# Reordering of the retention/attention turns' tail on VectorE and ScalarE: head statistics and gating, first two output-projection operand splits, and a Sqrt table warm-up

A Trainium2 kernel in raw Bass, reviewed for correctness before it was run.

## The reference

~~~python
import jax, jax.numpy as jnp
from jax import lax
import numpy as np
D_MODEL = 2048
BATCH = 1
SEQ = 256
DEPTH = 1
GRID_W = 64
MIX_WIDTH = D_MODEL
NA_WIDTH = D_MODEL // 4
NA_HEAD_DIM = 64
NA_HEADS = NA_WIDTH // NA_HEAD_DIM
NA_WIN_ROWS = 8
NA_WIN_COLS = 16
RW_WIDTH = 3 * D_MODEL // 8
RW_HEAD_DIM = 64
RW_HEADS = RW_WIDTH // RW_HEAD_DIM
DECAY_LORA = 64
ICLR_LORA = 64
GATE_LORA = 128
RET_WIDTH = MIX_WIDTH - NA_WIDTH - RW_WIDTH
RET_HEAD_DIM = 128
RET_HEADS = RET_WIDTH // RET_HEAD_DIM
RET_CHUNK = 128
NA_IN_COLS = 3 * NA_WIDTH
RW_IN_COLS = 3 * RW_WIDTH + 2 * DECAY_LORA + 2 * ICLR_LORA + GATE_LORA
RET_IN_COLS = 4 * RET_WIDTH
IN_COLS = NA_IN_COLS + RW_IN_COLS + RET_IN_COLS
D_FF = 4 * D_MODEL
NORM_EPS = 1e-6
LNX_EPS = 64e-5
kernel_name = 'hybrid_natten_rwkv7_retention_encoder'
def rms_norm(x, g):
    xf = x.astype(jnp.float32)
    y = xf * lax.rsqrt(jnp.mean(xf * xf, axis=-1, keepdims=True) + NORM_EPS)
    return (y * g.astype(jnp.float32)).astype(x.dtype)
def split_heads(u, n_heads):
    return u.reshape(*u.shape[:-1], n_heads, u.shape[-1] // n_heads)
def neighbourhood_attention(q, k, v, rpb):
    b, t, h, d = q.shape
    rows = t // GRID_W
    kh = min(NA_WIN_ROWS, rows)
    kw = NA_WIN_COLS
    scale = d ** -0.5
    qg = jnp.moveaxis(q.reshape(b, rows, GRID_W, h, d), 1, 0)
    kg = k.reshape(b, rows, GRID_W, h, d)
    vg = v.reshape(b, rows, GRID_W, h, d)
    row_ids = jnp.arange(rows)
    row_start = jnp.clip(row_ids - kh // 2, 0, rows - kh)
    cols = jnp.arange(GRID_W)
    col_idx = jnp.clip(cols - kw // 2, 0, GRID_W - kw)[:, None] + jnp.arange(kw)[None, :]
    col_bias = rpb[:, :, col_idx - cols[:, None] + (NA_WIN_COLS - 1)]
    def row_block(args):
        q_row, i, s = args
        k_nb = lax.dynamic_slice_in_dim(kg, s, kh, axis=1)[:, :, col_idx]
        v_nb = lax.dynamic_slice_in_dim(vg, s, kh, axis=1)[:, :, col_idx]
        sc = jnp.einsum('bqhd,brqchd->bhqrc', q_row, k_nb).astype(jnp.float32) * scale
        row_off = s + jnp.arange(kh) - i + (NA_WIN_ROWS - 1)
        bias = jnp.transpose(col_bias[:, row_off], (0, 2, 1, 3))
        sc = sc + bias.astype(jnp.float32)[None]
        p = jax.nn.softmax(sc.reshape(b, h, GRID_W, kh * kw), axis=-1)
        p = p.reshape(b, h, GRID_W, kh, kw).astype(v.dtype)
        return jnp.einsum('bhqrc,brqchd->bqhd', p, v_nb)
    out = lax.map(row_block, (qg, row_ids, row_start))
    return jnp.moveaxis(out, 0, 1).reshape(b, t, h * d)
def token_shift(z, mu_prev, mu_next):
    z_prev = jnp.pad(z[:, :-1], ((0, 0), (1, 0), (0, 0)))
    z_next = jnp.pad(z[:, 1:], ((0, 0), (0, 1), (0, 0)))
    return z + mu_prev * (z_prev - z) + mu_next * (z_next - z)
def dir_stack(fwd, bwd):
    return jnp.moveaxis(jnp.stack([fwd, jnp.flip(bwd, axis=1)], axis=0), 2, 0)
def rwkv7_step(state, inp):
    r, w, k, v, a, bb = inp
    sa = jnp.einsum('dbhvk,dbhk->dbhv', state, a)
    state = state * w[..., None, :] + sa[..., :, None] * bb[..., None, :] + v[..., :, None] * k[..., None, :]
    return state, jnp.einsum('dbhvk,dbhk->dbhv', state, r)
def rwkv7_mixer(z, mu_prev, mu_next, w0, w2, a0, a2, k_k, k_a, r_k, g2, lnx_g, lnx_b):
    f32 = jnp.float32
    bsz, t, _ = z.shape
    z = token_shift(z, mu_prev, mu_next)
    o1 = 3 * RW_WIDTH + 2 * DECAY_LORA
    r, k, v, wd, ad, gd = jnp.split(z, [RW_WIDTH, 2 * RW_WIDTH, 3 * RW_WIDTH, o1, o1 + 2 * ICLR_LORA], axis=-1)
    wd = wd.reshape(bsz, t, 2, DECAY_LORA)
    ad = ad.reshape(bsz, t, 2, ICLR_LORA)
    w = (w0 + jnp.einsum('btdr,drc->btdc', jnp.tanh(wd), w2)).astype(f32)
    decay = jnp.exp(-jnp.exp(-jax.nn.softplus(-w) - 0.5))
    a = jax.nn.sigmoid((a0 + jnp.einsum('btdr,drc->btdc', ad, a2)).astype(f32))
    g = jax.nn.sigmoid(gd) @ g2
    r32, k32, v32 = r.astype(f32), k.astype(f32), v.astype(f32)
    kk = split_heads(k32 * k_k, RW_HEADS)
    kk = kk / jnp.maximum(jnp.sqrt(jnp.sum(kk * kk, axis=-1, keepdims=True)), 1e-12)
    kd = split_heads(k32[:, :, None] * (1.0 + (a - 1.0) * k_a), RW_HEADS)
    b_vec = kk[:, :, None] * split_heads(a, RW_HEADS)
    dec_h = split_heads(decay, RW_HEADS)
    rh = split_heads(r32, RW_HEADS)
    vh = split_heads(v32, RW_HEADS)
    xs = (dir_stack(rh, rh), dir_stack(dec_h[:, :, 0], dec_h[:, :, 1]),
          dir_stack(kd[:, :, 0], kd[:, :, 1]), dir_stack(vh, vh),
          dir_stack(-kk, -kk), dir_stack(b_vec[:, :, 0], b_vec[:, :, 1]))
    state0 = jnp.zeros((2, bsz, RW_HEADS, RW_HEAD_DIM, RW_HEAD_DIM), f32)
    _, ys = lax.scan(rwkv7_step, state0, xs)
    y = jnp.moveaxis(ys[:, 0] + jnp.flip(ys[:, 1], axis=0), 0, 1)
    mu = jnp.mean(y, axis=-1, keepdims=True)
    var = jnp.mean(jnp.square(y - mu), axis=-1, keepdims=True)
    y = ((y - mu) * lax.rsqrt(var + LNX_EPS)).reshape(bsz, t, RW_WIDTH) * lnx_g + lnx_b
    bonus = jnp.sum(rh[:, :, None] * kd * r_k, axis=-1, keepdims=True) * vh[:, :, None]
    y = y + jnp.sum(bonus, axis=2).reshape(bsz, t, RW_WIDTH)
    return (y * g).astype(z.dtype)
def rotary_interleaved(x, ang):
    x2 = x.astype(jnp.float32).reshape(*x.shape[:-1], x.shape[-1] // 2, 2)
    c = jnp.cos(ang)[None, :, None, :]
    s = jnp.sin(ang)[None, :, None, :]
    x0, x1 = x2[..., 0], x2[..., 1]
    return jnp.stack([x0 * c - x1 * s, x0 * s + x1 * c], axis=-1).reshape(x.shape)
def retention_mixer(q, k, v, g):
    f32 = jnp.float32
    bsz, t, _ = q.shape
    n_chunks = t // RET_CHUNK
    d = RET_HEAD_DIM
    q, k, v, g = (split_heads(u, RET_HEADS) for u in (q, k, v, g))
    theta = 1.0 / (10000.0 ** jnp.linspace(0.0, 1.0, d // 2, dtype=f32))
    ang = jnp.arange(t, dtype=f32)[:, None] * theta[None, :]
    q = rotary_interleaved(q, ang)
    k = rotary_interleaved(k, ang) * (d ** -0.5)
    v = v.astype(f32)
    log_gamma = jnp.log(1.0 - 2.0 ** (-5.0 - jnp.arange(RET_HEADS, dtype=f32)))
    shape = (bsz, n_chunks, RET_CHUNK, RET_HEADS, d)
    qc, kc, vc = q.reshape(shape), k.reshape(shape), v.reshape(shape)
    idx = jnp.arange(RET_CHUNK, dtype=f32)
    dist = jnp.abs(idx[:, None] - idx[None, :])
    d_mask = jnp.exp(dist[None] * log_gamma[:, None, None])
    sc = jnp.einsum('bcnhk,bcmhk->bchnm', qc, kc) * d_mask
    intra = jnp.einsum('bchnm,bcmhv->bcnhv', sc, vc)
    key_dec_f = jnp.exp((RET_CHUNK - 1 - idx)[:, None] * log_gamma)[..., None]
    key_dec_b = jnp.exp(idx[:, None] * log_gamma)[..., None]
    s_f = jnp.einsum('bcmhk,bcmhv->bchkv', kc * key_dec_f, vc)
    s_b = jnp.einsum('bcmhk,bcmhv->bchkv', kc * key_dec_b, vc)
    chunk_dec = jnp.exp(RET_CHUNK * log_gamma)[:, None, None]
    def chunk_step(carry, s_c):
        return carry * chunk_dec + s_c, carry
    xs = jnp.moveaxis(jnp.stack([s_f, jnp.flip(s_b, axis=1)], axis=0), 2, 0)
    _, prev = lax.scan(chunk_step, jnp.zeros(xs.shape[1:], f32), xs)
    r_f = jnp.moveaxis(prev[:, 0], 0, 1)
    r_b = jnp.moveaxis(jnp.flip(prev[:, 1], axis=0), 0, 1)
    q_dec_f = jnp.exp((idx + 1.0)[:, None] * log_gamma)[..., None]
    q_dec_b = jnp.exp((RET_CHUNK - idx)[:, None] * log_gamma)[..., None]
    cross = (jnp.einsum('bcnhk,bchkv->bcnhv', qc * q_dec_f, r_f)
             + jnp.einsum('bcnhk,bchkv->bcnhv', qc * q_dec_b, r_b))
    o = (intra + cross).reshape(bsz, t, RET_HEADS, d)
    o = o * lax.rsqrt(jnp.mean(o * o, axis=-1, keepdims=True) + NORM_EPS)
    return (o * jax.nn.silu(g.astype(f32))).reshape(bsz, t, RET_WIDTH).astype(g.dtype)
def setup_inputs(seed: int = 0) -> dict:
    key = jax.random.key(seed)
    ks = jax.random.split(key, 24)
    f32 = jnp.float32
    def nrm(k, shape, scale):
        return jax.random.normal(k, shape, f32) * scale
    def gain(k, shape, base=1.0):
        return base + 0.05 * jax.random.normal(k, shape, f32)
    return {
        'x': nrm(ks[0], (BATCH, SEQ, D_MODEL), 1.0),
        'pre_mix_g': gain(ks[1], (DEPTH, D_MODEL)),
        'w_in': nrm(ks[2], (DEPTH, D_MODEL, IN_COLS), D_MODEL ** -0.5),
        'na_rpb': nrm(ks[3], (DEPTH, NA_HEADS, 2 * NA_WIN_ROWS - 1, 2 * NA_WIN_COLS - 1), 0.5),
        'rw_mu_prev': jax.random.uniform(ks[4], (DEPTH, RW_IN_COLS), f32, 0.0, 0.5),
        'rw_mu_next': jax.random.uniform(ks[5], (DEPTH, RW_IN_COLS), f32, 0.0, 0.5),
        'rw_w0': jax.random.uniform(ks[6], (DEPTH, 2, RW_WIDTH), f32, -4.0, 1.0),
        'rw_w2': nrm(ks[7], (DEPTH, 2, DECAY_LORA, RW_WIDTH), 0.5 * DECAY_LORA ** -0.5),
        'rw_a0': nrm(ks[8], (DEPTH, 2, RW_WIDTH), 0.5),
        'rw_a2': nrm(ks[9], (DEPTH, 2, ICLR_LORA, RW_WIDTH), 0.5 * ICLR_LORA ** -0.5),
        'rw_k_k': gain(ks[10], (DEPTH, RW_WIDTH), 0.85),
        'rw_k_a': gain(ks[11], (DEPTH, RW_WIDTH), 1.0),
        'rw_r_k': nrm(ks[12], (DEPTH, RW_HEADS, RW_HEAD_DIM), 0.1),
        'rw_g2': nrm(ks[13], (DEPTH, GATE_LORA, RW_WIDTH), GATE_LORA ** -0.5),
        'rw_lnx_g': gain(ks[14], (DEPTH, RW_WIDTH)),
        'rw_lnx_b': nrm(ks[15], (DEPTH, RW_WIDTH), 0.02),
        'w_out': nrm(ks[16], (DEPTH, MIX_WIDTH, D_MODEL), MIX_WIDTH ** -0.5),
        'post_mix_g': gain(ks[17], (DEPTH, D_MODEL)),
        'pre_mlp_g': gain(ks[18], (DEPTH, D_MODEL)),
        'w_up': nrm(ks[19], (DEPTH, D_MODEL, D_FF), D_MODEL ** -0.5),
        'w_down': nrm(ks[20], (DEPTH, D_FF, D_MODEL), D_FF ** -0.5),
        'post_mlp_g': gain(ks[21], (DEPTH, D_MODEL)),
    }
def reference(x, pre_mix_g, w_in, na_rpb, rw_mu_prev, rw_mu_next, rw_w0, rw_w2, rw_a0, rw_a2,
              rw_k_k, rw_k_a, rw_r_k, rw_g2, rw_lnx_g, rw_lnx_b, w_out, post_mix_g, pre_mlp_g,
              w_up, w_down, post_mlp_g):
    bsz, t, _ = x.shape
    for l in range(DEPTH):
        h = rms_norm(x, pre_mix_g[l])
        z = h @ w_in[l]
        za, zb, zc = jnp.split(z, [NA_IN_COLS, NA_IN_COLS + RW_IN_COLS], axis=-1)
        qa, ka, va = (split_heads(u, NA_HEADS) for u in jnp.split(za, 3, axis=-1))
        ya = neighbourhood_attention(qa, ka, va, na_rpb[l])
        yb = rwkv7_mixer(zb, rw_mu_prev[l], rw_mu_next[l], rw_w0[l], rw_w2[l], rw_a0[l], rw_a2[l],
                         rw_k_k[l], rw_k_a[l], rw_r_k[l], rw_g2[l], rw_lnx_g[l], rw_lnx_b[l])
        qc, kc, vc, gc = jnp.split(zc, 4, axis=-1)
        yc = retention_mixer(qc, kc, vc, gc)
        y = jnp.concatenate([ya, yb, yc], axis=-1) @ w_out[l]
        x = x + rms_norm(y, post_mix_g[l])
        h = rms_norm(x, pre_mlp_g[l])
        u = jnp.square(jax.nn.relu(h @ w_up[l])) @ w_down[l]
        x = x + rms_norm(u, post_mlp_g[l])
    return x
_drawn_inputs = setup_inputs
def setup_inputs(seed=0):
    import zlib
    import numpy as np
    out = dict(_drawn_inputs(seed))
    spreads = {}
    factors = {'rw_w2': 2.84, 'rw_k_k': 4.04, 'rw_lnx_b': 5.356}
    for name, (base, spread) in spreads.items():
        noise = np.random.default_rng([zlib.crc32(name.encode()), seed]).standard_normal(out[name].shape)
        drawn = base * np.exp(spread * noise) if base else spread * noise
        out[name] = __import__('jax').numpy.asarray(drawn.astype(out[name].dtype))
    for name, factor in factors.items():
        out[name] = (out[name] * factor).astype(out[name].dtype)
    return out
~~~

## The kernel before

This version passed the check below.

Parts that the change does not touch are left out, as marked.

~~~python
from contextlib import ExitStack
import math
import numpy as np
import concourse.bass as bass
from concourse import mybir
ALU = mybir.AluOpType
ACT = mybir.ActivationFunctionType
F32 = mybir.dt.float32
F32R = mybir.dt.float32r
AX_X = mybir.AxisListType.X
P = 128
T = 256
TT = T // P
D = 2048
KT = D // P
NA_W, RW_W, RET_W = D // 4, 3 * D // 8, 3 * D // 8
NA_HEADS, NA_HD = NA_W // 64, 64
GRID_W, ROWS, WIN = 64, T // 64, 16
NA_T, RW_CT, RET_CT = 3 * NA_W // P, RW_W // P, RET_W // P
RW_T = 3 * RW_CT + 3
RET_T = 4 * RET_CT
NR_T = NA_T + RET_T
W_IN_T = NR_T + RW_T
FF = 4 * D
FF_T = FF // P
C = 64
NC = T // C
LEVELS = [2, 4, 8, 16, 32]
EPS, LNX_EPS = 1e-6, 64e-5
DECAY = math.exp(-0.5)
HALF = 1024
HALF_KT = KT // 2
RAW = 4
SPLIT = 3
HELD = 3
U_RING = 4
OUT_H = 2 * W_IN_T
UP_H = OUT_H + 2 * KT
DOWN_H = UP_H + 2 * FF_T
END_H = DOWN_H + 2 * FF_T
WD, AD, GD = 3 * RW_CT, 3 * RW_CT + 1, 3 * RW_CT + 2
R_, K_, V_ = (lambda n: n), (lambda n: RW_CT + n), (lambda n: 2 * RW_CT + n)
RW_ORDER = [WD, AD, R_(0), K_(0), V_(0), V_(1), R_(1), K_(1), R_(2), K_(2), V_(2), V_(3), R_(3), K_(3), R_(4), K_(4),
            V_(4), V_(5), R_(5), K_(5), GD]
RW_GROUPS, NR_GROUPS, UP_GROUPS = (RW_T + 1) // 2, NR_T // 2, FF_T // 2
GROUPS = RW_GROUPS + NR_GROUPS
GROUP_OF = {ct: n // 2 for n, ct in enumerate(RW_ORDER)}
# ... lines 48 to 57 left out
DEPTHS = KT * W_IN_T
DENSE_STEP, DENSE_GAPS = 8, 2 * RW_T
KEY_GAPS = 4
TURN_GAPS, TAIL_GAPS = KEY_GAPS + 2 * len(LEVELS), 3 * NC
TAIL_DEPTHS, LAST_DEPTHS = 4 * TAIL_GAPS, 24
ATTEND_GAPS, RETAIN_GAPS = 4, 2
MIX_GAPS = 1 + NA_T // 3 * ATTEND_GAPS + (RET_CT - NA_T // 3) * RETAIN_GAPS
MIX_DEPTHS = 19 * KT // 2
# ... lines 66 to 76 left out
DONE = depths_before()
SPARE = 12
def reached(g):
    return max(DONE[g], DONE[g + 1] - SPARE)
HI_LAG, LO_LAG, DRAIN_LAG, SHIFT_LAG = 2, 5, 2, 6
VEC = {}
# ... lines 83 to 87 left out
VEC_N = _at
# ... lines 89 to 94 left out
CST, CST_N = offsets(("ident", P), ("ones", P), ("bm", 4 * P), ("off", (len(LEVELS) + 1) * C), ("eye", C), ("keep", T))
LATE, LATE_N = offsets(("flip", P), ("win", GRID_W), ("cos", T), ("sin", T))
# ... lines 97 to 138 left out
def layer(nc, x, pre_mix_g, w_in, na_rpb, rw_mu_prev, rw_mu_next, rw_w0, rw_w2, rw_a0, rw_a2, rw_k_k, rw_k_a,
          rw_r_k, rw_g2, rw_lnx_g, rw_lnx_b, w_out, post_mix_g, pre_mlp_g, w_up, w_down, post_mlp_g,
          cst_d, late_d, decay_d, out):
    with ExitStack() as ctx:
        def sb(name, shape, dt=F32):
            return ctx.enter_context(nc.sbuf_tensor(name, shape, dt))
        def sem(name):
            return ctx.enter_context(nc.semaphore(name))
# ... lines 147 to 155 left out
        ARENA = 32896
        LATER = ARENA - 2 * (2 * HELD - 2) * HALF
        arena = sb("arena", [P, LATER])
        with nc.sbuf_tensor("arena_later", [P, ARENA - LATER], F32) as arena_later:
# ... lines 160 to 162 left out
        psum = ctx.enter_context(nc.psum_tensor("psum", [P, 8, 512], F32))
        bank = [psum[:, b] for b in range(8)]
        LORA_BANK = [2, 4]
        scores = psum[:, 2:4].rearrange("p e (t k) -> p e t k", t=TT)
        ONT_BANK = [2, 3, 7]
# ... lines 168 to 192 left out
        MAIN_T = (X1 - NR_MAIN) // T
# ... lines 194 to 222 left out
        ZPAD_TILE = (X1 - 4 * (T + 2) - NR_MAIN) // T
# ... lines 224 to 267 left out
        W_ = Q1 + 1536
# ... lines 269 to 358 left out
        PE_STARTS = {15: "root", 19: "lora"}
        STARTS = {12: "square", 18: "root", 20: "norm", 21: "lora", 26: "sums_0", 29: "keys_0",
# ... lines 361 to 376 left out
        BIAS_H = next(h for h in range(OUT_H) if HALF_KT * (h - SPLIT + 1) + LO_LAG >= bias_from) + RAW
        OUT_ORDER = list(range(NA_T // 3, NA_T // 3 + RW_CT)) + list(range(NA_T // 3)) + \
# ... lines 379 to 394 left out
        def slot_free(eng, h):
            if spare_slot(h) is not None:
                eng.wait_ge(s["gemm_half"], h - 2 * HELD - 2)
                eng.wait_ge(s["y_lo"], KT)
            elif UP_H <= h < UP_H + 2:
                eng.wait_ge(s["held_free"], h - UP_H + 1)
            elif h == UP_H + 2:
                eng.wait_ge(s["gemm_half"], UP_H - 2 * HELD)
            elif h >= SPLIT:
                eng.wait_ge(s["gemm_half"], h - SPLIT + 1)
        NORM_ORDER = [0, 3, 1, 4, 2, 5, 6, 7, 9, 10, 8, 11, 12, 13, 14, 15]
        NORM_EARLY = NORM_ORDER[:4]
# ... lines 407 to 426 left out
        def _(sp):
# ... lines 428 to 442 left out
            def fetch(h):
# ... lines 444 to 447 left out
                if len(src.shape) == 3:
                    dst = dst.rearrange("p (k c) -> p k c", k=HALF_KT)
                sp.dma_start(dst, src).then_inc(raw_in[h % RAW], 16)
            fetch(0)
            fetch(1)
# ... lines 453 to 458 left out
            for i in range(ROWS):
                half = GRID_W * (i % 2)
                for r in range(ROWS):
                    src = bass.AP(tensor=na_rpb.tensor, offset=(r - i + 7) * 31 + WIN - 1 - (GRID_W - 1),
                                  ap=[[1, GRID_W], [15 * 31, NA_HEADS], [1, GRID_W]])
                    dst = bias[half:half + GRID_W, :, i // 2, r * GRID_W:(r + 1) * GRID_W]
                    sp.dma_start(dst, src).then_inc(s["bias_in"], 16)
            sp.dma_start(table, late_d).then_inc(s["table_in"], 16)
            sp.dma_start(decay.rearrange("p h x -> p (h x)"), decay_d).then_inc(s["decay_in"], 16)
            for h in range(BIAS_H, OUT_H + KT):
                fetch(h)
            sp.wait_ge(s["y_lo"], KT)
            sp.dma_start(x1, x[0].rearrange("(t p) d -> p t d", p=P)).then_inc(s["x_again"], 16)
            sp.dma_start(gains, post_mix_g.broadcast_to([P, D])).then_inc(s["gain_in"], 16)
# ... lines 473 to 485 left out
        def _(pool):
# ... lines 487 to 569 left out
            for i in range(RET_CT):
                drained(pool, NA_T + RET_CT + i)
                pool.wait_ge(s["qk_ready"], 2 * i)
                for n, src in enumerate((ret_q(i), ret_k(i))):
                    pool.tensor_tensor(qk_cos[:, n], src, late_const("cos"), ALU.mult).then_inc(s["rot_in"], 1)
                pool.wait_ge(s["st_done"], i)
                pool.wait_ge(s["rot_in"], 4 * i + 2)
# ... lines 577 to 589 left out
        def _(dve):
            step = [0]
            def nxt(ins):
                link(dve, step, "dve_step", ins)
            dve.memset(eps, EPS).then_inc(s["eps_set"], 1)
            dve.memset(zpad[:, 0], 0.0).then_inc(s["pad_free"], 1)
            dve.memset(zpad[:, 1], 0.0).then_inc(s["pad_free"], 1)
# ... lines 597 to 607 left out
            nxt(dve.tensor_scalar(small[:, 64:64 + RW_T], vect("mup"), -1.0, 1.0, ALU.mult, ALU.add))
            dve.tensor_tensor(small[:, 64:64 + RW_T], small[:, 64:64 + RW_T], vect("mun"), ALU.subtract).then_inc(
                s["coef_ready"], 1)
            dve.tensor_scalar(small[:, 32:32 + RW_CT], vect("ka"), -1.0, 1.0, ALU.mult, ALU.add)
            dve.tensor_scalar(small[:, 48:48 + RW_CT], vect("kk"), -1.0, None, ALU.mult).then_inc(s["coef_ready"], 1)
            def split_h(gain, blocks=range(KT)):
                for k in blocks:
                    dve.wait_ge(s["h_hi"], gain[1] + k + 1)
                    dve.scalar_tensor_tensor(act_lo[:, k], bank[2 + k % 6][:, 0:T], vect(gain[0])[:, k:k + 1],
                                             act_hi[:, k].bitcast(F32), ALU.mult, ALU.subtract).then_inc(s["h_lo"], 1)
            def lo(h):
                dve.wait_ge(s["hi_half"], h + 1)
                slot_free(dve, h)
                dve.tensor_tensor(by_half(h, low(h)), by_pair(h, raw[:, h % RAW]), by_half(h, high(h)).bitcast(F32),
                                  ALU.subtract).then_inc(s["lo_half"], 1)
            split_h(("g1", 0), range(10))
            lo(0)
# ... lines 625 to 640 left out
            def gap():
# ... lines 642 to 648 left out
                at["gap"] += 1
            def crossed(dst, src, name):
                half = slice(NC, 2 * NC)
                for e in range(2):
# ... lines 653 to 655 left out
                last.then_inc(s[name], 1)
            def transposed(dst, src, d, name):
                half = slice(d * NC, (d + 1) * NC)
                dve.transpose(dst[:, half].rearrange("p n t -> p (n t)"), src[:, half].rearrange("p n t -> p (n t)")).then_inc(
                    s[name], 1)
            def feed(t):
# ... lines 662 to 670 left out
            def tilde(t, p):
                r_i = zr[:, t]
                def sums(d):
# ... lines 674 to 680 left out
                    if d == 0:
                        dve.tensor_tensor(ce, cs, s_i, ALU.subtract).then_inc(s["cum_ready"], 1)
                    else:
                        dve.tensor_tensor(chunks(ce), chunks(cs)[:, :, C - 1:C].broadcast_to([P, NC, C]), chunks(cs),
                                          ALU.subtract).then_inc(s["cum_ready"], 1)
                        dve.wait_ge(s["cum_ready"], 5 * t + 4)
                        dve.tensor_tensor(cs, ce, s_i, ALU.add).then_inc(s["cum_ready"], 1)
# ... lines 688 to 850 left out
            N = RW_CT * NC
            stage_a(gap, feed, tilde, products, level, chunk, STARTS, closing=norm_steps(slice(0, RW_CT - 1), 1))
            gap()
            def take_turned(t):
                dve.wait_ge(s["yt_done"], t // 2 + 1)
                dve.tensor_scalar(y_rw[:, t], yt_bank[t // 2][:, (t % 2) * T:(t % 2 + 1) * T], vect("lg")[:, t:t + 1],
                                  vect("lb")[:, t:t + 1], ALU.mult, ALU.add).then_inc(s["yt_taken"], 1)
            def scale_q(i):
# ... lines 859 to 862 left out
                last.then_inc(s["q_ready"], 1)
            drained(dve, NA_T)
            dve.wait_ge(s["y_added"], 2 * RW_CT)
            scale_q(0)
# ... lines 867 to 886 left out
            def summed_recurrence():
                dve.wait_ge(s["yt_taken"], RW_CT)
                dve.tensor_tensor(y_rw, y_rw, zr, ALU.add).then_inc(s["y_rw_sum"], 1)
            def gated_recurrence():
                dve.wait_ge(s["y_rw_sum"], 1)
                dve.wait_ge(s["gate_ready"], 3)
                dve.tensor_tensor(y_rw, y_rw, gate, ALU.mult).then_inc(s["y_rw_ready"], 1)
            def rotate(i):
                drained(dve, NA_T + i)
                if i == 0:
                    dve.wait_ge(s["table_in"], 16)
# ... lines 898 to 905 left out
                rinv = small[:, 168 + 2 * e:170 + 2 * e]
                dve.wait_ge(s["p_ready"], 4 * i + (2 * e + 2))
                dve.reciprocal(rinv, small[:, 164 + 2 * e:166 + 2 * e]).then_inc(s["rinv_ready"], 1)
                dve.wait_ge(s["rinv_ready"], 2 * i + (e + 1))
                dve.tensor_tensor(sx[:, e], sx[:, e], rinv.unsqueeze(2).broadcast_to([P, TT, T]),
                                  ALU.mult).then_inc(s["p_scaled"], 1)
            def take_p(i, e):
                dve.wait_ge(s["pt_done"], 2 * i + (e + 1))
                dve.tensor_copy(pts[:, e], bank[4].rearrange("p (a b q) -> p a b q", a=2, b=2)).then_inc(
                    s["pt_ready"], 1)
            def decayed(i):
                dve.wait_ge(s["decay_in"], 16)
                dve.wait_ge(s["st_done"], i + 1)
                dve.wait_ge(s["ro_done"], i)
                for m in range(TT):
                    last = dve.tensor_tensor(sts[:, m], bank[0][:, m * T:(m + 1) * T],
                                             decay[:, i, P - m * P:P - m * P + T], ALU.mult)
                last.then_inc(s["st_ready"], 1)
            def mean_of_heads(first, end):
                ss = small[:, 176 + TT * first:176 + TT * end]
                dve.wait_ge(s["ro_ready"], 3 * end)
                dve.tensor_scalar(ss, ss, 1.0 / P, EPS, ALU.mult, ALU.add).then_inc(s["ret_ms"], 1)
            def gated_heads(first, end):
                ss = small[:, 176 + TT * first:176 + TT * end]
                part = first // 4
                dve.wait_ge(s["ret_root"], part + 1)
                dve.reciprocal(ss, ss).then_inc(s["ret_rs"], 1)
                dve.wait_ge(s["ret_rs"], part + 1)
                o_flat = o_all[:, first:end].rearrange("p h t v -> p (h t) v")
                dve.tensor_tensor(o_flat, o_flat, ss.unsqueeze(2).broadcast_to([P, (end - first) * TT, P]),
                                  ALU.mult).then_inc(s["on_ready"], 1)
                dve.wait_ge(s["silu_sig"], part + 1)
                dve.tensor_tensor(ret_g[:, first:end], ret_g[:, first:end], silu_s[:, first:end],
                                  ALU.mult).then_inc(s["silu_ready"], 1)
            def take_heads(n):
                dve.wait_ge(s["silu_ready"], n // 2 + 1)
                dve.wait_ge(s["ont_done"], n + 1)
                dve.tensor_tensor(y_f[:, 2 * n:2 * n + 2], bank[ONT_BANK[n]].rearrange("p (a t) -> p a t", a=2),
                                  ret_g[:, 2 * n:2 * n + 2], ALU.mult).then_inc(s["yf_ready"], 1)
            def turn(i):
                attend, more = i < NA_T // 3, i < NA_T // 3 - 1
                if more:
                    scale_q(i + 1)
                if attend:
                    for e in range(2):
                        scale_p(i, e)
                decayed(i)
                gap()
                if i == RET_CT - 2:
                    mean_of_heads(0, RET_CT - 2)
                if attend:
                    take_p(i, 0)
                    gap()
                    take_p(i, 1)
                    gap()
                    if more:
                        maxima(i + 1)
                if i == 0:
                    summed_recurrence()
                    gated_recurrence()
                if i < RET_CT - 1:
                    rotate(i + 1)
                if i == RET_CT - 2:
                    gated_heads(0, RET_CT - 2)
                if i == RET_CT - 1:
                    take_heads(0)
                    take_heads(1)
                gap()
            rotate(0)
            maxima(0)
            for i in range(RET_CT):
                turn(i)
            assert at["lo"] == OUT_H + 2 and at["gap"] == len(DONE) - 1
            step[0] = base + NA_T // 3
            def rest_of(n):
                k = OUT_ORDER[n]
                src = y_rw[:, n] if n < RW_CT else y_na[:, k] if k < NA_T // 3 else y_f[:, n - RW_CT - NA_T // 3]
                dve.wait_ge(s["y_hi"], n + 1)
                dve.tensor_tensor(act_lo[:, k], src, act_hi[:, k].bitcast(F32), ALU.subtract).then_inc(s["y_lo"], 1)
            rest_of(0)
            mean_of_heads(RET_CT - 2, RET_CT)
            rest_of(1)
            gated_heads(RET_CT - 2, RET_CT)
            take_heads(2)
            for n in range(2, KT, 2):
                lo(OUT_H + 1 + n // 2)
                rest_of(n)
                rest_of(n + 1)
            for h in range(OUT_H + 1 + KT // 2, UP_H):
                lo(h)
            def out_half(t, j):
                return psum[:, 4 * t + 2 * j:4 * t + 2 * j + 2].rearrange("p b n -> p (b n)")
            def gained(stage, t, between=nothing):
                rs = small[:, 200 + 16 * stage + t:201 + 16 * stage + t]
                count = TT * stage + t + 1
                dve.wait_ge(s["yss_done"], 2 * count - 1)
                dve.tensor_tensor(y_sb[:, t, 0:HALF], out_half(t, 0), gains[:, 0:HALF], ALU.mult)
                between()
                dve.wait_ge(s["yss_done"], 2 * count)
                nxt(dve.tensor_tensor(y_sb[:, t, HALF:D], out_half(t, 1), gains[:, HALF:D], ALU.mult))
                dve.wait_ge(s["yroot_done"], count)
                dve.reciprocal(rs, rs).then_inc(s["yrs_done"], 1)
                dve.wait_ge(s["yrs_done"], count)
                return rs
            def add_half(dst, t, j, rs, name):
                cols = slice(j * HALF, (j + 1) * HALF)
                dve.scalar_tensor_tensor(dst[:, t, cols], y_sb[:, t, cols], rs, x1[:, t, cols], ALU.mult,
                                         ALU.add).then_inc(s[name], 1)
            def token_root(t):
                rs = small[:, 232 + t:233 + t]
                dve.wait_ge(s["hroot_done"], t + 1)
                dve.reciprocal(rs, rs).then_inc(s["hrs_done"], 1)
            dve.wait_ge(s["x_again"], 16)
            dve.wait_ge(s["gain_in"], 16)
            rs = gained(0, 0)
            for j in range(2):
                add_half(x1, 0, j, rs, "x1_ready")
            rs = gained(0, 1, lambda: lo(UP_H))
            for j in range(2):
                add_half(x1, 1, j, rs, "x1_ready")
            def split_x1(blocks):
                for k in blocks:
                    dve.wait_ge(s["h_hi"], KT + k + 1)
                    dve.scalar_tensor_tensor(act_lo[:, k], norm_place(k), vect("g2")[:, k:k + 1],
                                             act_hi[:, k].bitcast(F32), ALU.mult, ALU.subtract).then_inc(s["h_lo"], 1)
            split_x1(range(HALF_KT))
            lo(UP_H + 1)
            split_x1(range(HALF_KT, KT))
            lo(UP_H + 2)
            token_root(0)
# ... lines 1036 to 1046 left out
            def u_rest(m):
                dve.wait_ge(s["uhi_done"], m + 1)
                dve.tensor_tensor(u_lo[:, m % U_RING], u[:, m], u_hi[:, m % U_RING].bitcast(F32),
                                  ALU.subtract).then_inc(s["ulo_done"], 1)
            lo(DOWN_H)
            u_rest(0)
# ... lines 1053 to 1064 left out
        def _(act):
# ... lines 1066 to 1071 left out
            act.wait_ge(s["eps_set"], 1)
            act.activation(small[:, 241:242], eps, ACT.Sqrt)
            for t in range(TT):
                act.wait_ge(s[("x_in", "x_in_next")[t]], 16)
                act.activation(x_n[:, t], x_in[:, t], ACT.Square, accum_out=small[:, t:t + 1]).then_inc(s["ss_done"], 1)
                act.wait_ge(s["ss_done"], t + 1)
                act.activation(small[:, 4 + t:5 + t], small[:, t:t + 1], ACT.Sqrt, bias=eps, scale=1.0 / D).then_inc(
                    s["sq_done"], 1)
            act.wait_ge(s["vec_ready"], 1)
# ... lines 1081 to 1085 left out
            def hi(h):
                raw_landed(act, h)
                slot_free(act, h)
                act.activation(by_half(h, high(h)), by_pair(h, raw[:, h % RAW]), ACT.Copy).then_inc(s["hi_half"], 1)
            split_h(("g1", 0), range(10))
            hi(0)
            split_h(("g1", 0), range(10, KT))
            act.wait_ge(s["coef_ready"], 2)
            def to_zs(g):
                tiles = group_tiles(g)
                act.wait_ge(s["gemm_half"], 2 * (tiles[-1] + 1))
                act.wait_ge(s["pad_free"], g + 1)
                ps = bank[6 + g % 2][:, 0:len(tiles) * T]
# ... lines 1099 to 1103 left out
            def to_nr(g):
                tiles = group_tiles(g)
                j = tiles[0] - RW_T
                act.wait_ge(s["gemm_half"], 2 * (tiles[-1] + 1))
                if j + 1 >= ZPAD_TILE:
                    act.wait_ge(s["pad_free"], 2 + RW_GROUPS)
# ... lines 1110 to 1114 left out
                if j >= MAIN_T + 6:
                    act.wait_ge(s["tilde_ready"], 2 * RW_CT)
                    act.wait_ge(s["query_ready"], 2 * RW_CT)
                    act.wait_ge(s["kd_summed"], RW_CT)
                act.activation(cut(nr_at(j), 2 * T), bank[6 + g % 2], ACT.Copy).then_inc(s["bank_free"], 1)
            at = {"gap": 0, "hi": 1, "drain": 0}
            def drain_until(depth):
# ... lines 1122 to 1136 left out
            def feed(t):
# ... lines 1138 to 1141 left out
                def root():
                    act.wait_ge(s["kk_summed"], t + 1)
                    act.wait_ge(s["tilde_ready"], 2 * t)
                    act.activation(kk_ss, bank[2][:, 0:T], ACT.Sqrt).then_inc(s["kk_root"], 1)
                    if t == 0:
                        act.wait_ge(s["pad_free"], 3)
# ... lines 1148 to 1161 left out
            def tilde(t, p):
# ... lines 1163 to 1177 left out
                def again(d):
                    act.wait_ge(s["tilde_ready"], 2 * t + (d + 1))
                    act.wait_ge(s["query_ready"], 2 * t + (d + 1))
                    for v in (ar[p][:, d], bk[:, d]):
                        last = act.activation(v[C:P, :, 2 * C:3 * C], v[C:P, :, 0:C], ACT.Copy)
                    last.then_inc(s["again_ready"], 1)
                return [key_scales, lambda: decays(0), nothing, lambda: again(0), lambda: decays(1), nothing,
                        lambda: again(1)]
            def products(t, p, steps, early):
# ... lines 1187 to 1195 left out
                for d in range(2):
                    act.activation(uv_d[C:P, d, :, 0, :], v_ps[C:P], ACT.Copy)
                    last = act.activation(uv_d[0:C, d, :, 1, :], v_ps[0:C], ACT.Copy)
                last.then_inc(s["v_taken"], 1)
                act.wait_ge(s["bkt_done"], t + 1)
                for e in range(2):
                    act.activation(bkt[p][:, e], bank[4 + e].rearrange("p (n k) -> p n k", k=C), ACT.Copy).then_inc(
                        s["bkt_ready"], 1)
                steps[2]()
# ... lines 1205 to 1216 left out
            def chunk(b, q, n):
                gy = [bank[e][:, 0:2 * C].rearrange("p (d v) -> p d v", d=2) for e in range(2)]
                both = slice(n, 2 * NC - n, 2 * NC - 1 - 2 * n)
                def g():
                    act.wait_ge(s["gy_done"], 4 * b + (n + 1))
                    act.activation(gs[0:C], gy[0][0:C], ACT.Copy).then_inc(s["g_low"], 1)
                def u():
                    act.wait_ge(s["u_done"], 4 * b + (n + 1))
                    act.activation(uv[q][0:C, both, 0], bank[3][0:C, 0:2 * C].rearrange("p (d v) -> p d v", d=2),
                                   ACT.Copy).then_inc(s["u_low"], 1)
                def y():
                    if n >= 2:
                        return
                    act.wait_ge(s["y_done"], 4 * b + (n + 1))
                    y_i = chunks(zk[:, b])
                    order = slice(n, NC - n, NC - 1 - 2 * n)
                    act.activation(y_i[0:C, order], gy[1][0:C], ACT.Copy)
                    act.activation(y_i[C:P, order], gy[0][C:P], ACT.Copy).then_inc(s["y_copied"], 1)
                return g, u, y
            rstd = small[:, 128:128 + RW_CT * NC]
            def root(tiles, count):
                act.wait_ge(s["ln_ms"], count)
                part = rstd[:, tiles.start * NC:tiles.stop * NC]
                act.activation(part, part, ACT.Sqrt).then_inc(s["ln_root"], 1)
            def take_gate(n):
                act.wait_ge(s["gate_done"], n + 1)
                act.activation(gate[:, 2 * n:2 * n + 2].rearrange("p a t -> p (a t)"), gate_bank[n], ACT.Copy).then_inc(
                    s["gate_ready"], 1)
            stage_a(gap, feed, tilde, products, level, chunk, STARTS,
                    closing=[nothing] * 5 + [lambda: root(slice(0, RW_CT - 1), 1)],
                    tail=[lambda n=n: take_gate(n) for n in range(3)])
            for t in range(TT):
                act.wait_ge(s["vna_done"], t + 1)
                act.wait_ge(s["y_added"], 2 * RW_CT)
                act.activation(v_na[:, t], bank[t], ACT.Copy).then_inc(s["vna_ready"], 1)
            gap()
            root(slice(RW_CT - 1, RW_CT), 2)
            gap()
            def gate_heads(first, end):
                part = first // 4
                ss = small[:, 176 + TT * first:176 + TT * end]
                drained(act, NA_T + 3 * RET_CT + end - 1)
                g_, s_ = ret_g[:, first:end], silu_s[:, first:end]
                act.wait_ge(s["ret_ms"], part + 1)
                act.activation(ss, ss, ACT.Sqrt).then_inc(s["ret_root"], 1)
                act.wait_ge(s["y_rw_ready"], 1)
                act.activation(s_, g_, ACT.Sigmoid).then_inc(s["silu_sig"], 1)
            def weights(i):
                act.wait_ge(s["mx_ready"], i + 1)
                for e in range(2):
                    for t in range(TT):
                        n = 2 * e + t
                        act.activation(sx[:, e, t], sx[:, e, t], ACT.Exp, bias=small[:, 160 + n:161 + n],
                                       accum_out=small[:, 164 + n:165 + n]).then_inc(s["p_ready"], 1)
            def turn(i):
                attend, more = i < NA_T // 3, i < NA_T // 3 - 1
                act.wait_ge(s["vt_done"], i + 1)
                act.wait_ge(s["ro_done"], i)
                act.activation(v_tok, bank[5][:, 0:T].rearrange("p (t v) -> p t v", t=TT), ACT.Copy).then_inc(
                    s["v_tok_ready"], 1)
                gap()
                if i == RET_CT - 2:
                    gate_heads(0, RET_CT - 2)
                if attend:
                    gap()
                    gap()
                    if more:
                        weights(i + 1)
                    act.wait_ge(s["o_done"], i + 1)
                    for h in range(T // GRID_W):
                        last = act.activation(y_na[:, i, h * GRID_W:(h + 1) * GRID_W], backwards(bank[1], h * GRID_W),
                                              ACT.Copy)
                    last.then_inc(s["y_na_ready"], 1)
                act.wait_ge(s["ro_done"], i + 1)
                act.wait_ge(s["ro_ready"], 3 * i)
                act.wait_ge(s["y_rw_ready"], 1)
                act.activation(o_all[:, i].rearrange("p t v -> p (t v)"), bank[5][:, T:2 * T],
                               ACT.Copy).then_inc(s["ro_ready"], 1)
                for t in range(TT):
                    act.activation(junk[:, t], bank[5][:, T + t * P:T + (t + 1) * P], ACT.Square,
                                   accum_out=small[:, 2 * i + 176 + t:2 * i + 177 + t]).then_inc(s["ro_ready"], 1)
                gap()
            weights(0)
            for i in range(RET_CT):
                turn(i)
            drain_rest()
            assert at["hi"] == OUT_H + 2 and at["drain"] == GROUPS and at["gap"] == len(DONE) - 1
            def head_of(n):
                k = OUT_ORDER[n]
                if n < RW_CT:
                    act.wait_ge(s["y_rw_ready"], 1)
                    src = y_rw[:, n]
                elif k < NA_T // 3:
                    act.wait_ge(s["y_na_ready"], k + 1)
                    src = y_na[:, k]
                else:
                    h = n - RW_CT - NA_T // 3
                    act.wait_ge(s["yf_ready"], h // 2 + 1)
                    src = y_f[:, h]
                act.wait_ge(s["gemm_half"], OUT_H)
                act.activation(act_hi[:, k], src, ACT.Copy).then_inc(s["y_hi"], 1)
            head_of(0)
            head_of(1)
            gate_heads(RET_CT - 2, RET_CT)
            for n in range(2, KT, 2):
                hi(OUT_H + 1 + n // 2)
                head_of(n)
                head_of(n + 1)
            for h in range(OUT_H + 1 + KT // 2, UP_H):
                hi(h)
            def half_squares(j, src, out, base, rs, count, sums_done, part_done, root_done):
                total = small[:, base + j:base + j + 1]
                act.activation(out, src, ACT.Square, accum_out=total).then_inc(s[sums_done], 1)
                act.wait_ge(s[sums_done], 2 * count + j + 1)
                if j == 0:
                    act.activation(rs, total, ACT.Identity, bias=eps, scale=1.0 / D).then_inc(s[part_done], 1)
                else:
                    act.wait_ge(s[part_done], count + 1)
                    act.activation(rs, total, ACT.Sqrt, bias=rs, scale=1.0 / D).then_inc(s[root_done], 1)
            def out_square(stage, t, j):
                base = 192 + 16 * stage
                if t == TT - 1 and j == 1:
                    act.wait_ge(s["gemm_half"], (UP_H, END_H)[stage])
                else:
                    act.wait_ge(s["quarter_done"], 3 * stage + 2 * t + j + 1)
                half_squares(j, psum[:, 4 * t + 2 * j:4 * t + 2 * j + 2].rearrange("p b n -> p (b n)"),
                             square_out[:, 0, t, j], base + 2 * t, small[:, base + 8 + t:base + 9 + t],
                             TT * stage + t, "yss_done", "ypart_done", "yroot_done")
            def x1_square(t, j):
                act.wait_ge(s["x1_ready"], 2 * t + j + 1)
                half_squares(j, x1[:, t, j * HALF:(j + 1) * HALF], square_out[:, 1, t, j], 224 + 2 * t,
                             small[:, 232 + t:233 + t], t, "hss_done", "hpart_done", "hroot_done")
            out_square(0, 0, 0)
            out_square(0, 0, 1)
            hi(UP_H)
            out_square(0, 1, 0)
            hi(UP_H + 1)
            x1_square(0, 0)
            out_square(0, 1, 1)
            x1_square(0, 1)
            for k in range(KT):
                act.wait_ge(s["xt_done"], KT + max(NORM_ORDER.index(k), NORM_ORDER.index(norm_mate(k))) + 1)
                if norm_mate(k) < k:
                    act.wait_ge(s["h_lo"], KT + norm_mate(k) + 1)
                act.activation(act_hi[:, k], norm_place(k), ACT.Copy, scale=vect("g2")[:, k:k + 1]).then_inc(s["h_hi"], 1)
            hi(UP_H + 2)
            x1_square(1, 0)
# ... lines 1364 to 1366 left out
            act.wait_ge(s["scale_done"], 1)
            act.activation(token_scale, bank[7][:, 0:T], ACT.Copy).then_inc(s["scale_ready"], 1)
            def copy_halves(q):
                act.wait_ge(s["gemm_half"], UP_H + 4 * (q + 1))
                act.wait_ge(s["relu_free"], q + 1)
                halves = psum[:, 2 * (q % 2):2 * (q % 2) + 2].rearrange("p n (a t) -> p n a t", a=2)
                act.activation(relu_t[:, q % 2].rearrange("p (n t) -> p n t", n=2), halves[:, :, 0], ACT.Copy).then_inc(
                    s["half_copied"], 1)
            for h in range(UP_H + SPLIT + 2, DOWN_H):
# ... lines 1376 to 1378 left out
            def u_split(m):
                act.wait_ge(s["relu_free"], 3 + m // 2)
                act.wait_ge(s["gemm_half"], DOWN_H - 1 if m < U_RING else DOWN_H + 2 * (m - U_RING) + 2)
                act.activation(u_hi[:, m % U_RING], u[:, m], ACT.Copy).then_inc(s["uhi_done"], 1)
            hi(DOWN_H)
            u_split(0)
# ... lines 1385 to 1394 left out
        def _(pe):
            def turned(src, first, ready):
                def turn_block(k, t):
                    if k in (0, KT // 2):
                        pe.wait_ge(s[ready], 2 * t + 1 + k // (KT // 2))
                    return pe.transpose(bank[2 + k % 6][:, t * P:(t + 1) * P], src[:, t, k * P:(k + 1) * P], ident)
                for k in range(6):
                    turn_block(k, 0)
# ... lines 1403 to 1413 left out
            def depth(dst, h, kt):
# ... lines 1415 to 1421 left out
                if kt % HALF_KT == HALF_KT - 1:
                    last.then_inc(s["gemm_half"], 1)
            def up_depth(b, h, kt):
                at = (kt % HALF_KT) * P
# ... lines 1426 to 1430 left out
                if kt % HALF_KT == HALF_KT - 1:
                    last.then_inc(s["gemm_half"], 1)
            at_gap = [0]
            def gap():
# ... lines 1435 to 1679 left out
            def turn(i):
# ... lines 1681 to 1705 left out
                if attend:
                    pe.wait_ge(s["pt_ready"], 2 * i + 2)
                    pe.wait_ge(s["y_na_ready"], i)
                    for kt in range(TT):
                        for e in range(2):
# ... lines 1711 to 1743 left out
            def rows(n, lhs_hi, lhs_lo, first=False):
                pe.wait_ge(s["lo_half"], 2 * n + 1)
                if first and n == OUT_H // 2:
                    part(n, lhs_hi, lhs_lo, 0, 0, True)
                    pe.wait_ge(s["yf_ready"], 2)
                    pe.wait_ge(s["lo_half"], 2 * n + 2)
                    part(n, lhs_hi, lhs_lo, 0, 1, True)
                    pe.wait_ge(s["ro_ready"], 3 * RET_CT)
                    part(n, lhs_hi, lhs_lo, 1, 0, True).then_inc(s["gemm_half"], 1)
                    pe.wait_ge(s["bank_free"], GROUPS)
                    turn_o(2)
                    pe.wait_ge(s["yf_ready"], RET_CT // 2)
                    part(n, lhs_hi, lhs_lo, 1, 1, True).then_inc(s["gemm_half"], 1)
                    return
                for j in range(2):
# ... lines 1759 to 1761 left out
                    if first and j == 0:
                        pe.wait_ge(s["bank_free"], GROUPS + UP_GROUPS)
                    part(n, lhs_hi, lhs_lo, 0, j, first).then_inc(s["gemm_half"], 1)
            def held_rows(depths):
                for n, lhs_hi, lhs_lo in depths:
# ... lines 1767 to 1772 left out
                for j in range(2):
                    for n, lhs_hi, lhs_lo in depths:
# ... lines 1775 to 1780 left out
                        elif final:
                            last.then_inc(s["gemm_half"], 2 * HELD)
            for n in range(KT - HELD):
                pe.wait_ge(s["y_lo"], n + 1)
                rows(OUT_H // 2 + n, act_hi[:, OUT_ORDER[n]], act_lo[:, OUT_ORDER[n]], n == 0)
            pe.wait_ge(s["y_lo"], KT)
            held_rows([(OUT_H // 2 + n, act_hi[:, OUT_ORDER[n]], act_lo[:, OUT_ORDER[n]])
                       for n in range(KT - HELD, KT)])
# ... lines 1789 to 1822 left out
_INS = ("x", "pre_mix_g", "w_in", "na_rpb", "rw_mu_prev", "rw_mu_next", "rw_w0", "rw_w2", "rw_a0", "rw_a2", "rw_k_k",
        "rw_k_a", "rw_r_k", "rw_g2", "rw_lnx_g", "rw_lnx_b", "w_out", "post_mix_g", "pre_mlp_g", "w_up", "w_down",
        "post_mlp_g")
def kernel(**inputs):
# ... lines 1827 to 1832 left out
    args = [nc.dram_tensor(n, a.shape, mybir.dt.from_np(a.dtype), kind="ExternalInput").ap() for n, a in arrays.items()]
    args.append(nc.dram_tensor("out_x", (1, T, D), F32, kind="ExternalOutput").ap())
# ... lines 1835 to 1838 left out
~~~

## The change

The change moves work off the stretch between the mixing turns and the output projection. The mean, root and sigmoid for the first four retention heads start at the head of turn `RET_CT - 2`, ahead of that turn's background GEMM gap. The first two hi/lo operand splits for `w_out` run inside the last turn. They wait only for the GEMM half that last reads their `act_hi` columns, and a dummy Sqrt loads the table early for the second `gate_heads`.

~~~diff
--- before.py
+++ after.py
@@ -941,19 +941,24 @@
                 dve.wait_ge(s["silu_ready"], n // 2 + 1)
                 dve.wait_ge(s["ont_done"], n + 1)
                 dve.tensor_tensor(y_f[:, 2 * n:2 * n + 2], bank[ONT_BANK[n]].rearrange("p (a t) -> p a t", a=2),
                                   ret_g[:, 2 * n:2 * n + 2], ALU.mult).then_inc(s["yf_ready"], 1)
+            def rest_of(n):
+                k = OUT_ORDER[n]
+                src = y_rw[:, n] if n < RW_CT else y_na[:, k] if k < NA_T // 3 else y_f[:, n - RW_CT - NA_T // 3]
+                dve.wait_ge(s["y_hi"], n + 1)
+                dve.tensor_tensor(act_lo[:, k], src, act_hi[:, k].bitcast(F32), ALU.subtract).then_inc(s["y_lo"], 1)
             def turn(i):
                 attend, more = i < NA_T // 3, i < NA_T // 3 - 1
                 if more:
                     scale_q(i + 1)
                 if attend:
                     for e in range(2):
                         scale_p(i, e)
-                decayed(i)
-                gap()
                 if i == RET_CT - 2:
                     mean_of_heads(0, RET_CT - 2)
+                decayed(i)
+                gap()
                 if attend:
                     take_p(i, 0)
                     gap()
                     take_p(i, 1)
@@ -967,8 +972,10 @@
                     rotate(i + 1)
                 if i == RET_CT - 2:
                     gated_heads(0, RET_CT - 2)
                 if i == RET_CT - 1:
+                    rest_of(0)
+                    rest_of(1)
                     take_heads(0)
                     take_heads(1)
                 gap()
             rotate(0)
@@ -976,16 +983,9 @@
             for i in range(RET_CT):
                 turn(i)
             assert at["lo"] == OUT_H + 2 and at["gap"] == len(DONE) - 1
             step[0] = base + NA_T // 3
-            def rest_of(n):
-                k = OUT_ORDER[n]
-                src = y_rw[:, n] if n < RW_CT else y_na[:, k] if k < NA_T // 3 else y_f[:, n - RW_CT - NA_T // 3]
-                dve.wait_ge(s["y_hi"], n + 1)
-                dve.tensor_tensor(act_lo[:, k], src, act_hi[:, k].bitcast(F32), ALU.subtract).then_inc(s["y_lo"], 1)
-            rest_of(0)
             mean_of_heads(RET_CT - 2, RET_CT)
-            rest_of(1)
             gated_heads(RET_CT - 2, RET_CT)
             take_heads(2)
             for n in range(2, KT, 2):
                 lo(OUT_H + 1 + n // 2)
@@ -1260,8 +1260,22 @@
                 act.wait_ge(s["ret_ms"], part + 1)
                 act.activation(ss, ss, ACT.Sqrt).then_inc(s["ret_root"], 1)
                 act.wait_ge(s["y_rw_ready"], 1)
                 act.activation(s_, g_, ACT.Sigmoid).then_inc(s["silu_sig"], 1)
+            def head_of(n):
+                k = OUT_ORDER[n]
+                if n < RW_CT:
+                    act.wait_ge(s["y_rw_ready"], 1)
+                    src = y_rw[:, n]
+                elif k < NA_T // 3:
+                    act.wait_ge(s["y_na_ready"], k + 1)
+                    src = y_na[:, k]
+                else:
+                    h = n - RW_CT - NA_T // 3
+                    act.wait_ge(s["yf_ready"], h // 2 + 1)
+                    src = y_f[:, h]
+                act.wait_ge(s["gemm_half"], OUT_H - 1 if k < HALF_KT else OUT_H)
+                act.activation(act_hi[:, k], src, ACT.Copy).then_inc(s["y_hi"], 1)
             def weights(i):
                 act.wait_ge(s["mx_ready"], i + 1)
                 for e in range(2):
                     for t in range(TT):
@@ -1273,11 +1287,11 @@
                 act.wait_ge(s["vt_done"], i + 1)
                 act.wait_ge(s["ro_done"], i)
                 act.activation(v_tok, bank[5][:, 0:T].rearrange("p (t v) -> p t v", t=TT), ACT.Copy).then_inc(
                     s["v_tok_ready"], 1)
-                gap()
                 if i == RET_CT - 2:
                     gate_heads(0, RET_CT - 2)
+                gap()
                 if attend:
                     gap()
                     gap()
                     if more:
@@ -1286,8 +1300,12 @@
                     for h in range(T // GRID_W):
                         last = act.activation(y_na[:, i, h * GRID_W:(h + 1) * GRID_W], backwards(bank[1], h * GRID_W),
                                               ACT.Copy)
                     last.then_inc(s["y_na_ready"], 1)
+                if i == RET_CT - 1:
+                    head_of(0)
+                    head_of(1)
+                    act.activation(small[:, 241:242], eps, ACT.Sqrt)
                 act.wait_ge(s["ro_done"], i + 1)
                 act.wait_ge(s["ro_ready"], 3 * i)
                 act.wait_ge(s["y_rw_ready"], 1)
                 act.activation(o_all[:, i].rearrange("p t v -> p (t v)"), bank[5][:, T:2 * T],
@@ -1300,24 +1318,8 @@
             for i in range(RET_CT):
                 turn(i)
             drain_rest()
             assert at["hi"] == OUT_H + 2 and at["drain"] == GROUPS and at["gap"] == len(DONE) - 1
-            def head_of(n):
-                k = OUT_ORDER[n]
-                if n < RW_CT:
-                    act.wait_ge(s["y_rw_ready"], 1)
-                    src = y_rw[:, n]
-                elif k < NA_T // 3:
-                    act.wait_ge(s["y_na_ready"], k + 1)
-                    src = y_na[:, k]
-                else:
-                    h = n - RW_CT - NA_T // 3
-                    act.wait_ge(s["yf_ready"], h // 2 + 1)
-                    src = y_f[:, h]
-                act.wait_ge(s["gemm_half"], OUT_H)
-                act.activation(act_hi[:, k], src, ACT.Copy).then_inc(s["y_hi"], 1)
-            head_of(0)
-            head_of(1)
             gate_heads(RET_CT - 2, RET_CT)
             for n in range(2, KT, 2):
                 hi(OUT_H + 1 + n // 2)
                 head_of(n)
~~~

## The check

The check is the build for the chip, then a run in the instruction-level simulator with its race detector on. The run must end, and the outputs must be finite and agree with the reference within bounds. The ways it can end:

A. it passes
B. a data race: two accesses to the same memory (SBUF, PSUM or DRAM) that nothing orders, a PSUM bank conflict among them
C. a semaphore race: a wait that different increments can meet, or an increment or clear that is not ordered with a wait and can change what the wait sees
D. deadlock or hang: instructions wait on each other for ever, whether the build finds the cycle, the simulator stops, or the run times out
E. NaN or inf turns up in an output or on the way
F. wrong values: finite, but they differ from the reference by more than the check allows
G. a read of memory that was never written or still holds another tile's data, or an access out of bounds
H. the build refuses the kernel: no space, an operand or instruction that the hardware rules do not allow, or a check of the builder such as low-precision accumulation
I. the chip stops the program with an error

## The review, before the run

**Early operand split.** `OUT_ORDER` starts with k = 4, 5, both below `HALF_KT` = 8. Tile 56 of `w_in` is halves 112 and 113. Half 112 is the last to read `act_hi[:, 0:8]` and `act_lo[:, 0:8]`, and it brings `gemm_half` to 113 = `OUT_H - 1`. The new wait is therefore exact. Later k = 6, 7 also use 113, and k ≥ 8 still uses 114.

`rest_of` writes `act_lo` after `y_hi`, which ScalarE raises after its `gemm_half` wait, so that write is ordered too. `y_rw` has been final since turn 0 (`y_rw_ready`). `y_hi` and `y_lo` still count in n order.

**Cycle through the last turn.** VectorE `rest_of(0)` waits for ScalarE `head_of(0)`, which waits for PE half 112. That half needs `hi(112)` at depth 8·110+2 = 882 and `lo(112)` at 885. Both come before the first gap of turn 5 ends, where an even spread over the 21 gaps would reach about 897 depths. `decayed(5)` and `v_tok` also precede it. No loop.

**Mean moved ahead of `decayed(4)`.** It needs `ro_ready` ≥ 12, which is ScalarE turns 0 to 3. None of that needs `decayed(4)` or VectorE's next gap. Safe. The move is also required, because ScalarE now wants `ret_ms` before its own gap.

**Dummy Sqrt.** `small[:, 241:242]` is the scratch column already used at start-up. Later ScalarE self-waits such as `ss_done` order the two writes. `eps` is constant. Safe.

**PSUM.** `take_heads(0)` and `take_heads(1)` are only delayed. PE still waits `yf_ready` ≥ 2 before reusing banks 2 and 3.

**`gate_heads(0, RET_CT - 2)` before ScalarE's gap.** This place deserves the least trust. The function begins with `drained(act, NA_T + 3 * RET_CT + end - 1)`, tile 12+18+3 = 33. Tiles 32 and 33 form group 11+16 = 27, so the wait should be `bank_free` ≥ 28.

In the mixing phase `bank_free` is raised by ScalarE itself, in `to_nr`, which ScalarE issues from its own `gap()`. If group 27 is not drained by the last gap of turn 3, ScalarE waits for an increment that only its own later instruction makes.

Group 27 ends with `w_in` tile 54, at 55·16 = 880 depths. With `DRAIN_LAG` = 2 it is due at 882. The mixing phase starts at 912−152 = 760 and has 21 gaps. One comes before the turns and four in each of turns 0 to 3, so turn 3 ends with gap 16 and turn 4 opens with gap 17.

- An even spread gives DONE = 760+152·16//21 = 875 at gap 16 and 883 at gap 17.
- `reached(16)` = max(875, 883−12) = 875 < 882, and `reached(17)` = 883 ≥ 882.
- The drain then falls in gap 17. The old order ran `gap()` first and cleared by one depth. The new order waits before it.

If ScalarE stops there, `hi` stops as well, PE starves and VectorE waits on `silu_sig`. Everything hangs.

**What could save it.** `depths_before` and the body of `gap()` are not shown. The assertion `at["lo"] == OUT_H + 2` needs `lo(115)`, due at depth 909, by the last gap. An even spread under `reached` gives only 904 there. So either the last gap is special, or the spread is front-loaded, or the bound is `DONE[g + 1]`.

A spread over 20 gaps gives 881 at gap 16, still one short. A step of 8 gives 888 and would pass. A `DONE[g + 1]` bound gives 883 and would also pass. The margin is a few depths either way, and no visible line guarantees the drain before the wait.

**Numerics.** The arithmetic and operands are the same. Only the order changes.

Chances: A 0.38, B 0.06, C 0.02, D 0.49, E 0.01, F 0.02, G 0.01, H 0.01, I 0.00.

Forecast: D

## The result

The version deadlocked.

~~~text
DeadlockException: Deadlock detected!
simulate(): machine quiescent with 40 timeline(s) still parked — deadlock:
  core 0 I-11731: parked on DeviceAcquire { device: Engine { engine: PE, component: WAIT_STAGE }, role: OTHER, parts: DeviceParts { mask: 65535, mode: 0 } }
  core 0 I-11731: parked on SemWait { wait: SyncWait { sync_type: semaphore, id: 125, ant_name: Some("lo_half"), wait_mode: sem_ge_imm, wait_value: Some(113), wait_reg: None }, receive_overhead_ns: 29 }
  core 0 I-11732: parked on DeviceAcquire { device: Engine { engine: PE, component: WAIT_STAGE }, role: OTHER, parts: DeviceParts { mask: 65535, mode: 0 } }
  core 0 I-11733: parked on DeviceAcquire { device: Engine { engine: PE, component: WAIT_STAGE }, role: OTHER, parts: DeviceParts { mask: 65535, mode: 0 } }
  core 0 I-11734: parked on DeviceAcquire { device: Engine { engine: PE, component: WAIT_STAGE }, role: OTHER, parts: DeviceParts { mask: 65535, mode: 0 } }
  core 0 I-11735: parked on DeviceAcquire { device: Engine { engine: PE, component: WAIT_STAGE }, role: OTHER, parts: DeviceParts { mask: 65535, mode: 0 } }
  core 0 I-11736: parked on DeviceAcquire { device: Engine { engine: PE, component: WAIT_STAGE }, role: OTHER, parts: DeviceParts { mask: 65535, mode: 0 } }
  core 0 I-11737: parked on DeviceAcquire { device: Engine { engine: PE, component: WAIT_STAGE }, role: OTHER, parts: DeviceParts { mask: 65535, mode: 0 } }
  core 0 I-11738: parked on DeviceAcquire { device: Engine { engine: PE, component: WAIT_STAGE }, role: OTHER, parts: DeviceParts { mask: 65535, mode: 0 } }
  core 0 I-1174
~~~

## The repair

A later version passed the same check. Against the failing version:

~~~diff
--- before.py
+++ after.py
@@ -1282,44 +1282,46 @@
                         n = 2 * e + t
                         act.activation(sx[:, e, t], sx[:, e, t], ACT.Exp, bias=small[:, 160 + n:161 + n],
                                        accum_out=small[:, 164 + n:165 + n]).then_inc(s["p_ready"], 1)
             def turn(i):
                 attend, more = i < NA_T // 3, i < NA_T // 3 - 1
                 act.wait_ge(s["vt_done"], i + 1)
                 act.wait_ge(s["ro_done"], i)
                 act.activation(v_tok, bank[5][:, 0:T].rearrange("p (t v) -> p t v", t=TT), ACT.Copy).then_inc(
                     s["v_tok_ready"], 1)
+                gap()
                 if i == RET_CT - 2:
                     gate_heads(0, RET_CT - 2)
-                gap()
                 if attend:
                     gap()
                     gap()
                     if more:
                         weights(i + 1)
                     act.wait_ge(s["o_done"], i + 1)
                     for h in range(T // GRID_W):
                         last = act.activation(y_na[:, i, h * GRID_W:(h + 1) * GRID_W], backwards(bank[1], h * GRID_W),
                                               ACT.Copy)
                     last.then_inc(s["y_na_ready"], 1)
                 if i == RET_CT - 1:
+                    gap()
                     head_of(0)
                     head_of(1)
                     act.activation(small[:, 241:242], eps, ACT.Sqrt)
                 act.wait_ge(s["ro_done"], i + 1)
                 act.wait_ge(s["ro_ready"], 3 * i)
                 act.wait_ge(s["y_rw_ready"], 1)
                 act.activation(o_all[:, i].rearrange("p t v -> p (t v)"), bank[5][:, T:2 * T],
                                ACT.Copy).then_inc(s["ro_ready"], 1)
                 for t in range(TT):
                     act.activation(junk[:, t], bank[5][:, T + t * P:T + (t + 1) * P], ACT.Square,
                                    accum_out=small[:, 2 * i + 176 + t:2 * i + 177 + t]).then_inc(s["ro_ready"], 1)
-                gap()
+                if i < RET_CT - 1:
+                    gap()
             weights(0)
             for i in range(RET_CT):
                 turn(i)
             drain_rest()
             assert at["hi"] == OUT_H + 2 and at["drain"] == GROUPS and at["gap"] == len(DONE) - 1
             gate_heads(RET_CT - 2, RET_CT)
             for n in range(2, KT, 2):
                 hi(OUT_H + 1 + n // 2)
                 head_of(n)
~~~

## Which parts matter

Each of these was run through the same check:

- only the part of the repair at lines 1291 to 1293 (from `if i == RET_CT - 2:`) of the failing version: passed the check
- only the part of the repair at lines 1305 to 1305 (from `head_of(0)`) of the failing version: was refused by the build ("AssertionError:  /   line 1838, in kernel: layer(nc, *args) /   line 1064, in layer: @block.scalar")
- only the part of the repair at lines 1316 to 1316 (from `gap()`) of the failing version: was refused by the build ("AssertionError:  /   line 1838, in kernel: layer(nc, *args) /   line 1064, in layer: @block.scalar")

## Why

**The fault.** In ScalarE's `turn(i)` the change put these lines in front of the first `gap()` of turn 4:

`if i == RET_CT - 2:`
`gate_heads(0, RET_CT - 2)`

`gate_heads` begins with `drained(act, NA_T + 3 * RET_CT + end - 1)`, which is tile 12 + 18 + 3 = 33 of the NR tiles. Tiles 32 and 33 form group 11 + 16 = 27. By its name and use, that wait needs group 27 to have left its PSUM bank. Its body is left out.

In this phase ScalarE itself does that draining. `to_nr` ends in `.then_inc(s["bank_free"], 1)`, and it is issued from ScalarE's `gap()`.

In code order on ScalarE:
1. The last gap of turn 3.
2. The `v_tok` copy.
3. The wait in `gate_heads`.
4. The `gap()` that would issue `to_nr(27)`.

If group 27 is not drained by step 1, step 3 waits for step 4 on the same in-order engine.

**How the message follows.** PE is parked on `lo_half` at 113.
- `lo(h)` raises `lo_half` once per half, so the missing call is `lo(112)`. `rows` cannot be the waiter, because its smallest wait value is 2·57 + 1 = 115.
- `lo(112)` first waits `hi_half` at 113, which ScalarE's `hi(112)` raises.
- Nothing on PE's side holds `hi(112)` back. Its `slot_free` wait is `gemm_half` at 112 − 3 + 1 = 110.
- Group 27's drain also needs 2·55 = 110, and PE takes the halves in order and stands at half 112.
- With `HI_LAG` and `DRAIN_LAG` both 2, and the lags counted as the `BIAS_H` line counts `LO_LAG`, `hi(112)` and the drain fall due at the same depth, 882. Both would then lie in the gap that ScalarE never enters.

So PE waits for VectorE's `lo(112)`, which needs ScalarE's `hi(112)`, which stands behind ScalarE's wait on its own drain.

An even spread over the 21 mixing gaps gives `reached` = 875 at the last gap of turn 3 and 883 at the next. Depth 882 lies between. The same spread lets PE run on into the second gap of turn 4 (890 to 897) and stop at depth 896, where half 112 starts. That matches the message, but `depths_before` is left out.

**The repair.** The lines that put `gap()` back in front of `gate_heads(0, RET_CT - 2)` remove the fault. Alone they passed the check. They cure it: the drain and `hi(112)` are now issued before the wait, so the wait can be met.

The other two places move the last turn's closing `gap()` ahead of `head_of(0)` and `head_of(1)`. They have nothing to do with the deadlock, since the first part passes without them. Alone, each was refused by an assertion under `@block.scalar`. That fits the `at["gap"]` count, since one adds a gap and the other drops one.

The early `head_of` and `rest_of` calls, the dummy Sqrt and VectorE's earlier `mean_of_heads` stay in the passing part, so they are not the cause.

**Not settled.** The tool text breaks off before any ScalarE or VectorE line. ScalarE's park at `drained` is inferred from the code and the part run. VectorE may stop in a gap on `hi_half` or in `gated_heads` on `ret_root`. The true depth schedule and the bodies of `gap()` and `drained` are not shown.

## On a chip

It would hang on a chip too: the wait and the increment it needs sit on one engine in the wrong order, and the Trainium skill's PSUM page says ScalarE's queue is strict FIFO. Its page on debugging hangs lists an unsatisfiable set of semaphore waits as a cause of kernel hangs. Not run on a chip.

## The review in hindsight

The forecast was right. The deciding step was to expand `drained(act, NA_T + 3 * RET_CT + end - 1)` into group 27 and then ask who raises `bank_free`: "ScalarE waits for an increment that only its own later instruction makes." On an even spread, which the review could not confirm, the depth figures (882 due, 875 reached, 883 one gap later) then put the drain in exactly the gap that had moved. The part run supports that placing. The gap restored in front of the call is enough, and without it the program stops.

One detail of the chain was wrong. The review says "VectorE waits on `silu_sig`". In `gated_heads`, `dve.wait_ge(s["ret_root"], part + 1)` comes first, and `ret_root` is raised in `gate_heads` only after the `drained` wait. VectorE could therefore not get as far as `silu_sig`. It would stop on `ret_root`, or already in a gap on `hi_half`. The outcome is the same.

The places it closed held. The early operand split in the last turn, the earlier `mean_of_heads` and the dummy Sqrt all remain in the version that passed with only the first part of the repair.

## What to carry to other kernels

When a call moves across a scheduling point such as `gap()`, list the instructions that point issues on the same engine and compare them with every wait inside the moved call. A wait on an in-order engine must stand after every increment it needs that only this engine makes. Where background work is spread by a schedule, work out the trip in which the needed increment falls, since here one gap earlier was a deadlock and one gap later passed. A parked PE names the last link of the chain, so follow each missing increment back to the engine that should have made it.
